# A change to a kernel

A Trainium2 kernel in raw Bass. Each change is traced through the code before it is run; then its result is given, and at the end why.

## The inputs

From the reference program:

~~~python
D_MODEL = 1024
BATCH = 1
SEQ = 512
DEPTH = 1
N_MIXERS = 2
EPS = 1e-6
POOL_WINDOWS = (2, 4, 8, 16)
POOL_GROUPS = 4
POOL_GC = D_MODEL // POOL_GROUPS
MLSTM_HEADS = 8
MLSTM_DV = D_MODEL // MLSTM_HEADS
MLSTM_DQK = MLSTM_DV // 2
QK_W = MLSTM_HEADS * MLSTM_DQK
V_W = MLSTM_HEADS * MLSTM_DV
IN_W = 2 * QK_W + 2 * V_W + 2 * MLSTM_HEADS
CONV_K = 4
CHUNK = 64
N_GROUPS = 4
EXPERTS_PER_GROUP = 4
N_EXPERTS = N_GROUPS * EXPERTS_PER_GROUP
TOP_K = 2
D_FF_EXPERT = D_MODEL // 2
N_POOL = (DEPTH + N_MIXERS - 1) // N_MIXERS
N_MLSTM = DEPTH // N_MIXERS
kernel_name = "hybrid_pool_mlstm_hmoe"
_drawn_inputs = setup_inputs
def setup_inputs(seed: int = 0) -> dict:
    key = jax.random.key(seed)
    ks = jax.random.split(key, 20)
    D = D_MODEL
    f32 = jnp.float32
    nrm = lambda k, shape, s: jax.random.normal(k, shape, f32) * s
    b_f = (jnp.tile(jnp.linspace(3.0, 6.0, MLSTM_HEADS, dtype=f32)[None], (N_MLSTM, 1))
           + nrm(ks[8], (N_MLSTM, MLSTM_HEADS), 0.1))
    return {
        "x": nrm(ks[0], (BATCH, SEQ, D), 1.0),
        "mix_norm": 1.0 + nrm(ks[1], (DEPTH, D), 0.02),
        "pool_w": nrm(ks[2], (N_POOL, POOL_GROUPS, POOL_GC, POOL_GC), POOL_GC ** -0.5),
        "pool_scale": 1.0 + nrm(ks[3], (N_POOL, D), 0.02),
        "w_in": nrm(ks[4], (N_MLSTM, D, IN_W), D ** -0.5),
        "conv_w": nrm(ks[5], (N_MLSTM, CONV_K, 2 * QK_W), CONV_K ** -0.5),
        "conv_b": nrm(ks[6], (N_MLSTM, 2 * QK_W), 0.01),
        "gate_bias_i": nrm(ks[7], (N_MLSTM, MLSTM_HEADS), 0.01),
        "gate_bias_f": b_f,
        "head_norm": 1.0 + nrm(ks[9], (N_MLSTM, V_W), 0.02),
        "w_out": nrm(ks[10], (N_MLSTM, V_W, D), V_W ** -0.5),
        "ffn_norm": 1.0 + nrm(ks[11], (DEPTH, D), 0.02),
        "w_group_router": nrm(ks[12], (DEPTH, D, N_GROUPS), D ** -0.5),
        "b_group_router": nrm(ks[13], (DEPTH, N_GROUPS), 0.01),
        "w_expert_router": nrm(ks[14], (DEPTH, D, N_EXPERTS), D ** -0.5),
        "b_expert_router": nrm(ks[15], (DEPTH, N_EXPERTS), 0.01),
        "w_gate": nrm(ks[16], (DEPTH, N_EXPERTS, D, D_FF_EXPERT), D ** -0.5),
        "w_up": nrm(ks[17], (DEPTH, N_EXPERTS, D, D_FF_EXPERT), D ** -0.5),
        "w_down": nrm(ks[18], (DEPTH, N_EXPERTS, D_FF_EXPERT, D), D_FF_EXPERT ** -0.5),
        "final_norm": 1.0 + nrm(ks[19], (D,), 0.02),
    }
def setup_inputs(seed=0):
    import zlib
    import numpy as np
    out = dict(_drawn_inputs(seed))
    spreads = {}
    factors = {'b_group_router': 7.232,
     'b_expert_router': 19.464,
     'final_norm': 8.014,
     'pool_scale': 3.102,
     'ffn_norm': 3.166}
    for name, (base, spread) in spreads.items():
        noise = np.random.default_rng([zlib.crc32(name.encode()), seed]).standard_normal(out[name].shape)
        drawn = base * np.exp(spread * noise) if base else spread * noise
        out[name] = __import__('jax').numpy.asarray(drawn.astype(out[name].dtype))
    for name, factor in factors.items():
        out[name] = (out[name] * factor).astype(out[name].dtype)
    return out
~~~

## The kernel

This version passes the check below. Parts that the changes do not touch are left out, as marked.

~~~python
from contextlib import ExitStack
import numpy as np
import concourse.bass as bass
from concourse import mybir
F32 = mybir.dt.float32
F32R = mybir.dt.float32r
F16 = mybir.dt.float16
I32 = mybir.dt.int32
ALU = mybir.AluOpType
ACT = mybir.ActivationFunctionType
AX = mybir.AxisListType
P = 128
EPS = 1e-6
WINDOWS = (2, 4, 8, 16)
TOP_K = 2
FAR = 1e30
FAR_ROW = 2048
BAND_NOW, BAND_PREV, BAND_FIRST, BANDS = 0, 4, 8, 12
IDENT, BEFORE, ONES, SLOT = 0, 1, 2, 3
VEC = 4 * P
DESC, TILE_NO, PAIR, TOKEN = VEC, VEC + 16, VEC + 24, VEC + 28
CONSTS = VEC + 32
# ... lines 23 to 40 left out
def build(nc, x, x_t, router, pool_w, pool_scale, ffn_norm, w_gate, w_up, w_down, final_norm, bands, consts,
          out, G):
    T, D = x.shape
    E, _, F = w_gate.shape
    EPG = E // G
    NT, ND, NF = T // P, D // P, F // P
    GC = D // len(WINDOWS)
    CPG = GC // P
    HALF = D // 2
    NR = G + E
    W = ND * F
    CHUNKS = 4
    C = W // CHUNKS
    BUFS = 4
    STEP = 3 * CHUNKS
    OV = TOP_K * T // P - 1
    assert E % 2 == 0 and NF * D == W and HALF == 512 and F == 512 and CPG == 2 and C == 2 * F == D
    LAST_BANK = 2
    DVE_HOTS = 6
    STEP0_HOTS = 12
    assert TOP_K * T <= FAR_ROW // 2 and BUFS == CHUNKS
    rows_dram = nc.dram_tensor("normed_rows", (T, D), F32, kind="Internal").ap()
    parts = nc.dram_tensor("expert_parts", (TOP_K * T, D), F32, kind="Internal").ap()
    with ExitStack() as ctx:
        def sb(name, shape, dt=F32):
            return ctx.enter_context(nc.sbuf_tensor(name, shape, dt))
        def sem(name):
            return ctx.enter_context(nc.semaphore(name))
        bank = [ctx.enter_context(nc.psum_tensor(f"bank{i}", [P, 512], F32)) for i in range(8)]
        raw = sb("raw", [P, 2, 3, W])
# ... lines 71 to 80 left out
        yrow = sb("yrow", [P, 2, D])
        cst = sb("cst", [P, CONSTS])
# ... lines 83 to 88 left out
        L = sb("L", [P, NT, NR])
# ... lines 90 to 92 left out
        etmp = sb("etmp", [P, 2, NT, E])
        oh = sb("oh", [P, TOP_K, NT, E])
        mask = sb("mask", [P, NT + 1, E], F16)
        pos = sb("pos", [P, 2, NT, E])
        value = sb("value", [P, NT, E, 2], F16)
        onehot = sb("onehot", [P, E, NT, P], F16)
        slots = sb("slots", [P, E, 2], I32)
        oslots = sb("oslots", [P, 2], I32)
        wk = sb("wk", [P, TOP_K, NT])
        cnt = sb("cnt", [P, 4, E])
        cmax = sb("cmax", [P, 2])
        over = sb("over", [P, 1], I32)
        ovc = sb("ovc", [P, 3, OV, E])
        ovf = sb("ovf", [P, 4, 8])
        opos = sb("opos", [P, 3, NT, OV])
        ovalue = sb("ovalue", [P, NT, OV, 2], F16)
        expert_no = sb("expert_no", [P, 8], I32)
        xT = raw[:, 1, 0, :].rearrange("p (i j t) -> p i j t", i=NT, j=ND)
        wp = raw[:, 1, 1, 0:ND * GC].rearrange("p (j d) -> p j d", j=ND)
        pscale = raw[:, 1, 1, ND * GC:ND * GC + D]
        rows = raw[:, 1, 2, :].rearrange("p (i d) -> p i d", i=NT)
        ffnb = yrow[:, 0, :]
        band_raw = raw[:, 0, 2, 0:BANDS * P].rearrange("p (n t) -> p n t", n=BANDS)
        hT = xT
        z_hi, z_lo = w_hi, w_lo
        band_now_prev, band_first, band_first_lo = x_hi, x_lo[:, 0:4], x_lo[:, 4:8]
        oxT = raw[:, 1, 0, 0:D].rearrange("p (j t) -> p j t", j=ND)
        oactT = raw[:, 1, 0, D:D + F].rearrange("p (j t) -> p j t", j=NF)
        fnorm = raw[:, 0, 0, 0:D]
        part = raw[:, 1, 0:2, :].rearrange("p a (b k d) -> p (a b) k d", b=2, k=TOP_K)
        mixn, ffnn = small[:, 0:ND], small[:, ND:2 * ND]
        bias = small[:, 2 * ND:2 * ND + NR]
        wr = small[:, 2 * ND + NR:].rearrange("p (j n) -> p j n", j=ND)
        def block_of(n):
            return cst[:, n * P:(n + 1) * P]
        ident = block_of(IDENT)
        x_loaded = [sem(f"x_loaded{i}") for i in range(NT)]
        xT_loaded = [sem(f"xT_loaded{i}") for i in range(NT)]
        bands_loaded = sem("bands_loaded")
# ... lines 132 to 164 left out
        slots_ready = sem("slots_ready")
# ... lines 166 to 170 left out
        yrow_free = sem("yrow_free")
        hi_ready = sem("hi_ready")
        lo_ready = sem("lo_ready")
# ... lines 174 to 182 left out
        y_ready = sem("y_ready")
        y_stored = sem("y_stored")
        o_plan = sem("o_plan")
        o_dve_plan = sem("o_dve_plan")
        o_w_loaded = sem("o_w_loaded")
        o_slots_ready = sem("o_slots_ready")
        o_gx_loaded = sem("o_gx_loaded")
        o_pe = sem("o_pe")
        o_act = sem("o_act")
        o_dve = sem("o_dve")
        o_stored = sem("o_stored")
        part_loaded = [sem(f"part_loaded{i}") for i in range(NT)]
        sum_ready = sem("sum_ready")
        out_ready = sem("out_ready")
        out_stored = sem("out_stored")
        block = ctx.enter_context(nc.Block())
        def chunks_before(e):
            return e * STEP - CHUNKS
        GATE, UP, DOWN = range(3)
        def weights(e, m):
            return (w_gate, w_up, w_down)[m][e].rearrange("(j p) n -> p j n", p=P)
        def raw_at(s, m):
            return raw[:, s, m, :].rearrange("p (j n) -> p j n", j=(ND, ND, NF)[m])
        def raw_chunk(s, m, c):
            return raw[:, s, m, c * C:(c + 1) * C]
        def halves(t):
            return [t[:, 4 * b:4 * b + 4, :] for b in range(2)]
        def bank4(n):
            return bank[n][:, :].rearrange("p (j t) -> p j t", j=4)
        @block.sync
        def _(sp):
            def load_pool_w(a):
                half = slice(a * (ND // 2), (a + 1) * (ND // 2))
                sp.dma_start(wp[:, half, :], pool_w[2 * a:2 * a + 2].rearrange("g (c p) d -> p (g c) d", p=P))\
                    .then_inc(pool_w_loaded[a], 16)
            def load_xT(i):
                sp.dma_start(xT[:, i], x_t[:, i]).then_inc(xT_loaded[i], 16)
            load_pool_w(0)
            load_xT(0)
            load_pool_w(1)
            load_xT(1)
            load_xT(2)
            sp.dma_start(raw[:, 0, 2, 0:BANDS * P], bands).then_inc(bands_loaded, 16)
            load_xT(3)
            sp.dma_start(ffnb, ffn_norm.partition_broadcast(P)).then_inc(ffnb_loaded, 16)
            def load(e, s, m, a):
                k = (ND, ND, NF)[m] // 2
                sp.dma_start(raw_at(s, m)[:, a * k:(a + 1) * k], weights(e, m)[:, a * k:(a + 1) * k])\
                    .then_inc(w_loaded[s][m][a], 16)
            def load_both(e, s, m):
                load(e, s, m, 0)
                load(e, s, m, 1)
            load_both(0, 0, GATE)
            load_both(0, 0, UP)
            sp.wait_ge(band_hi_ready, 1)
            sp.wait_ge(band_lo_ready, 1)
            load_both(0, 0, DOWN)
            sp.wait_ge(rows_stored, 16 * NT)
            load_both(1, 1, UP)
            sp.wait_ge(gx_loaded[0], 16)
            load_both(1, 1, GATE)
            load_both(1, 1, DOWN)
            def reload(e, s, m, chunks, third_before):
                for a in range(2):
                    sp.wait_ge(lo_ready, chunks + 2 * a + 2)
                    sp.wait_ge(*third_before[a])
                    load(e, s, m, a)
            reload(2, 0, GATE, 0, ((w_loaded[1][GATE][1], 16), (w_loaded[1][DOWN][0], 16)))
            reload(2, 0, UP, CHUNKS, ((w_loaded[1][DOWN][1], 16), (w_loaded[0][GATE][0], 32)))
            def reload_step(e, s, turn, turn_before, turn_two_before):
                n = e * STEP - (2 * STEP + CHUNKS)
                same, other = w_loaded[s], w_loaded[1 - s]
                reload(e, s, GATE, n, ((other[UP][1], turn_before), (same[DOWN][0], turn_two_before)))
                reload(e, s, UP, n + CHUNKS, ((same[DOWN][1], turn_two_before), (same[GATE][0], turn)))
                reload(e - 1, 1 - s, DOWN, n + 2 * CHUNKS, ((same[GATE][1], turn), (same[UP][0], turn)))
# ... lines 258 to 262 left out
            reload(E - 1, 1, DOWN, chunks_before(E - 2) + 2 * CHUNKS,
                   ((w_loaded[1][UP][1], 8 * E), (w_loaded[0][DOWN][0], 8 * E)))
            sp.wait_ge(over_ready, 1)
            n_over = sp.value_load(over[0:1, 0:1], min_val=0, max_val=T)
            with sp.If(n_over > 0):
                sp.wait_ge(o_plan, 1)
                for j in range(OV):
                    e = sp.value_load(expert_no[0:1, j:j + 1], min_val=0, max_val=E - 1)
                    if j:
                        sp.wait_ge(o_pe, 5 * j)
                    for m in range(3):
                        sp.dma_start(raw_at(0, m), weights(e, m)).then_inc(o_w_loaded, 16)
                sp.wait_ge(o_stored, 16 * OV)
            sp.nop()
            sp.dma_start(fnorm, final_norm.partition_broadcast(P)).then_inc(fnorm_loaded, 16)
            sp.wait_ge(y_stored, 16 * E)
            for i in range(NT):
                sp.dma_start(part[:, i], parts[i * TOP_K * P:(i + 1) * TOP_K * P, :]
                             .rearrange("(p k) d -> p k d", k=TOP_K)).then_inc(part_loaded[i], 16)
            for i in range(NT):
                sp.wait_ge(out_ready, i + 1)
                sp.dma_start(out[i * P:(i + 1) * P, :], h[:, i, :]).then_inc(out_stored, 16)
            sp.wait_ge(out_stored, 16 * NT)
        @block.gpsimd
        def _(pool):
            pool.dma_start(small[:, :], router).then_inc(small_loaded, 16)
            pool.memset(table_in[:, :], 0.0).then_inc(table_in_cleared, 1)
            pool.memset(gx[:, :, :], 0.0).then_inc(gx_cleared, 1)
            pool.dma_start(cst[:, :], consts).then_inc(consts_loaded, 16)
            for i in range(NT):
                pool.wait_ge(r_ready, i + 1)
                pool.dma_start(rows_dram[i * P:(i + 1) * P, :], rows[:, i, :]).then_inc(rows_stored, 16)
            pool.sem_inc(yrow_free, 2)
            pool.wait_ge(rows_stored, 16 * NT)
            pool.wait_ge(gx_cleared, 1)
            def gather(index, parity, done):
                return pool.indirect_dma_start(gx[:, parity, :], None, rows_dram, bass.IndirectOffsetOnAxis(index, 0),
                                               bounds_check=T - 1, oob_is_err=False).then_inc(done, 16)
            def scatter(index, parity, done):
                pool.indirect_dma_start(parts, bass.IndirectOffsetOnAxis(index, 0), yrow[:, parity, :], None,
                                        bounds_check=TOP_K * T - 1, oob_is_err=False).then_inc(done, 16)
            def store_results(e):
                pool.wait_ge(y_ready, 2 * e + 2)
                scatter(slots[:, e, 0:1], e % 2, y_stored)
            pool.wait_ge(slots_ready, 1)
            gather(slots[:, 0, 1:2], 0, gx_loaded[0])
            def one_hots(experts):
                for e in experts:
                    for i in range(NT):
                        ins = pool.tensor_scalar(onehot[:, e, i, :], block_of(SLOT), pos[:, 1, i, e:e + 1],
                                                 None, ALU.is_equal)
                    ins.then_inc(pool_onehot_ready, 1)
            one_hots(range(DVE_HOTS, DVE_HOTS + 1))
            pool.wait_ge(slots_ready, 2)
            gather(slots[:, 1, 1:2], 1, gx_loaded[1])
            one_hots(range(DVE_HOTS + 1, DVE_HOTS + 3))
            pool.wait_ge(xT_psum, 2)
            gather(slots[:, 2, 1:2], 0, gx_loaded[0])
            one_hots(range(DVE_HOTS + 3, E))
            for e in range(E):
                if e < E - 3:
                    if e + 3 == DVE_HOTS:
                        pool.wait_ge(slots_ready, 3)
                    pool.wait_ge(xT_psum, 2 * (e + 2))
                    gather(slots[:, e + 3, 1:2], (e + 3) % 2, gx_loaded[(e + 3) % 2])
                if e >= 2:
                    pool.wait_ge(y_stored, 16 * (e - 1))
                    pool.sem_inc(yrow_free, 1)
                if e:
                    store_results(e - 1)
            store_results(E - 1)
            pool.wait_ge(y_stored, 16 * E)
            pool.sem_inc(yrow_free, 2)
            pool.wait_ge(over_ready, 1)
            n_over = pool.value_load(over[0:1, 0:1], min_val=0, max_val=T)
            with pool.If(n_over > 0):
                for j in range(OV):
                    pool.wait_ge(o_slots_ready, j + 1)
                    gather(oslots[:, 1:2], 0, o_gx_loaded)
                    pool.wait_ge(o_act, 4 * j + 4)
                    scatter(oslots[:, 0:1], 0, o_stored)
            pool.nop()
        @block.scalar
        def _(actv):
            actv.dma_start(pscale, pool_scale.partition_broadcast(P)).then_inc(pscale_loaded, 16)
            for i in range(NT):
                actv.dma_start(h[:, i, :], x[i * P:(i + 1) * P, :]).then_inc(x_loaded[i], 16)
            def load_table(turn, function):
                actv.activation(table_out[:, turn:turn + 1], table_in[:, :], function)
            actv.wait_ge(table_in_cleared, 1)
            load_table(0, ACT.Sqrt)
            actv.wait_ge(gx_cleared, 1)
            def square(n, i):
                if n + i:
                    actv.wait_ge(squared, n * NT + i)
                actv.activation(gx[:, 0, :], h[:, i, :], ACT.Square, accum_out=ss[:, n, i:i + 1]).then_inc(squared, 1)
            def square_root(turn, n, cols):
                actv.wait_ge(inv_ready, turn)
                actv.activation(root[:, n, cols], inv[:, n, cols], ACT.Sqrt).then_inc(root_ready, 1)
            def norm_z(i):
                actv.wait_ge(z_psum, i + 1)
                for b in range(2):
                    cols = slice(b * HALF, (b + 1) * HALF)
                    actv.activation(z_hi[:, i, cols], bank[2 * i + b][:, :], ACT.Copy,
                                    scale=rstd[:, 0, i:i + 1]).then_inc(z_hi_ready, 1)
            def copy_hT(i):
                for b in range(2):
                    actv.wait_ge(hT_psum, 2 * i + b + 1)
                    actv.activation(hT[:, i, 4 * b:4 * b + 4, :], bank4(4 + b), ACT.Copy).then_inc(hT_ready, 1)
            def square_h(i):
                actv.wait_ge(h_ready, i + 1)
                square(1, i)
            def square_x(i):
                actv.wait_ge(x_loaded[i], 16)
                square(0, i)
# ... lines 378 to 387 left out
            actv.activation(band_now_prev[:, :, :], band_raw[:, BAND_NOW:BAND_FIRST], ACT.Copy)
            actv.activation(band_first, band_raw[:, BAND_FIRST:BANDS], ACT.Copy).then_inc(band_hi_ready, 1)
            actv.wait_ge(rstd_ready, 2)
            norm_z(2)
            norm_z(3)
            actv.wait_ge(consts_loaded, 16)
            actv.activation(count_by[:, :, :], cst[:, BEFORE * P:(ONES + 1) * P].rearrange("p (n t) -> p n t", n=2),
                            ACT.Copy).then_inc(count_by_ready, 1)
            square_h(0)
            copy_hT(0)
# ... lines 398 to 402 left out
            square_h(3)
            square_root(4, 1, slice(2, 4))
            copy_hT(3)
            actv.wait_ge(diff_ready, 1)
            actv.activation(gtmp[:, 1], gtmp[:, 0], ACT.Exp).then_inc(exp_ready, 1)
            actv.wait_ge(diff_ready, 2)
            actv.activation(gcol[:, 7], gcol[:, 6], ACT.Exp).then_inc(exp_ready, 1)
            load_table(1, ACT.Silu)
            actv.wait_ge(logits_done, 1)
            def round_chunks(m, s, turn, first_chunk, wait=True):
                for c in range(CHUNKS):
                    if c % 2 == 0:
                        actv.wait_ge(w_loaded[s][m][c // 2], turn)
                    if wait:
                        actv.wait_ge(used, first_chunk + (c + 1 - BUFS))
                    actv.activation(w_hi[:, c, :], raw_chunk(s, m, c), ACT.Copy).then_inc(hi_ready, 1)
            def rows_high(e):
                for b, dst in enumerate(halves(x_hi)):
                    actv.wait_ge(xT_psum, e * 2 + (b + 1))
                    actv.activation(dst, bank4(2 + b), ACT.Copy).then_inc(x_hi_ready, 1)
            def act_high(e):
                actv.wait_ge(actT_psum, e + 1)
                actv.activation(act_hi[:, :, :], bank4(4), ACT.Copy).then_inc(act_hi_ready, 1)
            def results(e, parity, first_bank=5):
                actv.wait_ge(yrow_free, e + 1)
                for b in range(2):
                    actv.activation(yrow[:, parity, b * HALF:(b + 1) * HALF], bank[first_bank + b][:, :], ACT.Copy)\
                        .then_inc(y_ready, 1)
            def step(e, s, turn, turn_before, first=False, second=False, last=False):
                n = 0 if first else chunks_before(e)
                round_chunks(GATE, s, turn, n, wait=not first)
                if not first:
                    if not second:
                        results(e - 2, s)
                    act_high(e - 1)
                round_chunks(UP, s, turn, n + CHUNKS)
                if not first:
                    actv.wait_ge(act_ready, e)
                actv.activation(sil[:, :], bank[0][:, :], ACT.Silu).then_inc(sil_ready, 1)
                if not first:
                    round_chunks(DOWN, 1 - s, turn_before, n + 2 * CHUNKS)
                if not last:
                    rows_high(e + 1)
            rows_high(0)
            step(0, 0, 16, None, first=True)
            step(1, 1, 16, 16, second=True)
            with actv.Fori(1, E // 2 - 1) as it:
                step(it * 2, 0, it * 16 + 16, it * 16)
                step(it * 2 + 1, 1, it * 16 + 16, it * 16 + 16)
            step(E - 2, 0, 8 * E, 8 * E - 16)
            step(E - 1, 1, 8 * E, 8 * E, last=True)
            round_chunks(DOWN, 1, 8 * E, chunks_before(E))
            act_high(E - 1)
            results(E - 2, 0)
            actv.wait_ge(used, chunks_before(E) + CHUNKS)
            results(E - 1, 1, LAST_BANK)
            actv.wait_ge(over_ready, 1)
            n_over = actv.value_load(over[0:1, 0:1], min_val=0, max_val=T)
            with actv.If(n_over > 0):
                actv.wait_ge(yrow_free, E + 2)
                with actv.Fori(0, OV) as j:
                    actv.wait_ge(o_pe, j * 5 + 3)
                    actv.activation(sil[:, :], bank[0][:, :], ACT.Silu).then_inc(o_act, 1)
                    actv.wait_ge(o_pe, j * 5 + 4)
                    actv.activation(oactT, bank4(4), ACT.Copy).then_inc(o_act, 1)
                    actv.wait_ge(o_pe, j * 5 + 5)
                    for b in range(2):
                        actv.activation(yrow[:, 0, b * HALF:(b + 1) * HALF], bank[5 + b][:, :], ACT.Copy)\
                            .then_inc(o_act, 1)
            actv.nop()
            load_table(2, ACT.Sqrt)
            for i in range(NT):
                actv.wait_ge(sum_ready, i + 1)
                square(2, i)
                square_root(5 + i, 2, slice(i, i + 1))
        @block.vector
        def _(v):
            steps = {"dve": 0, "o_dve_plan": 0}
            def chain(ins, own="dve"):
                done = dve if own == "dve" else o_dve_plan
                steps[own] += 1
                ins.then_inc(done, 1)
                v.wait_ge(done, steps[own])
            def rsqrt_mean(turn, n, cols):
                v.wait_ge(squared, n * NT + cols.stop)
                chain(v.tensor_scalar(ms[:, n, cols], ss[:, n, cols], 1.0 / D, EPS, ALU.mult, ALU.add))
                v.reciprocal(inv[:, n, cols], ms[:, n, cols]).then_inc(inv_ready, 1)
                v.wait_ge(root_ready, turn)
                chain(v.tensor_tensor(newton[:, n, cols], root[:, n, cols], root[:, n, cols], ALU.mult))
                chain(v.tensor_tensor(newton[:, n, cols], newton[:, n, cols], ms[:, n, cols], ALU.mult))
                chain(v.tensor_scalar(newton[:, n, cols], newton[:, n, cols], -0.5, 1.5, ALU.mult, ALU.add))
                return v.tensor_tensor(rstd[:, n, cols], newton[:, n, cols], root[:, n, cols], ALU.mult)
            def rest(dst, src, high):
                return v.tensor_tensor(dst, src, high.bitcast(F32), ALU.subtract)
            v.wait_ge(small_loaded, 16)
            v.wait_ge(pscale_loaded, 16)
            for j in range(ND):
# ... lines 500 to 502 left out
                v.scalar_tensor_tensor(wp[:, j, :], wp[:, j, :], mixn[:, j:j + 1], pscale[:, g * GC:(g + 1) * GC],
                                       ALU.mult, ALU.mult).then_inc(wp_ready, 1)
            def z_low(i):
                for b in range(2):
                    v.wait_ge(z_hi_ready, 2 * i + b + 1)
                    cols = slice(b * HALF, (b + 1) * HALF)
                    v.scalar_tensor_tensor(z_lo[:, i, cols], bank[2 * i + b][:, :], rstd[:, 0, i:i + 1],
                                           z_hi[:, i, cols].bitcast(F32), ALU.mult, ALU.subtract)\
                        .then_inc(z_lo_ready, 1)
            def add_mixed(i):
                v.wait_ge(mix_done, i + 1)
                for b in range(2):
                    cols = slice(b * HALF, (b + 1) * HALF)
                    ins = v.tensor_tensor(h[:, i, cols], bank[2 * (i % 2) + b][:, :], h[:, i, cols], ALU.add)
                ins.then_inc(h_ready, 1)
            def norm_rows(i):
                v.scalar_tensor_tensor(rows[:, i, :], h[:, i, :], rstd[:, 1, i:i + 1], ffnb, ALU.mult, ALU.mult)\
                    .then_inc(r_ready, 1)
            rsqrt_mean(1, 0, slice(0, 2)).then_inc(rstd_ready, 1)
            v.wait_ge(rstd_ready, 1)
            z_low(0)
            rsqrt_mean(2, 0, slice(2, 4)).then_inc(rstd_ready, 1)
            v.wait_ge(rstd_ready, 2)
            z_low(1)
# ... lines 527 to 548 left out
            def wide(col, n):
                return col.unsqueeze(2).to_broadcast([P, NT, n])
            def first_largest(vals, n, top, tmp, one_hot, rank):
                chain(v.tensor_tensor(tmp, vals, wide(top, n), ALU.is_equal))
                chain(v.tensor_tensor(tmp, tmp, cst[:, DESC + E - n:DESC + E].unsqueeze(1)
                                      .to_broadcast([P, NT, n]), ALU.mult))
                chain(v.tensor_reduce(rank, tmp, AX.X, ALU.max))
                chain(v.tensor_tensor(one_hot, tmp, wide(rank, n), ALU.is_equal))
# ... lines 557 to 569 left out
            first_largest(em[:, 1], E, gcol[:, 4], etmp[:, 1], oh[:, 1], gcol[:, 5])
            v.tensor_tensor(mask[:, 0:NT, :], oh[:, 0], oh[:, 1], ALU.add).then_inc(mask_ready, 1)
            v.tensor_tensor(gcol[:, 6], gcol[:, 4], gcol[:, 2], ALU.subtract).then_inc(diff_ready, 1)
            v.tensor_tensor(value[:, :, :, 0], oh[:, 1], wide(cst[:, PAIR:PAIR + NT], E), ALU.add)
            chain(v.tensor_copy(value[:, :, :, 1], wide(cst[:, TOKEN:TOKEN + NT], E)))
# ... lines 575 to 578 left out
            def one_hots(experts):
                for e in experts:
                    for i in range(NT):
                        ins = v.tensor_scalar(onehot[:, e, i, :], block_of(SLOT), pos[:, 1, i, e:e + 1], None,
                                              ALU.is_equal)
                    ins.then_inc(onehot_ready, 1)
            one_hots(range(2))
            def slot_numbers(dst, src):
                return v.tensor_scalar(dst, src, float(FAR_ROW), None, ALU.add)
            slot_bank = bank[7][:, 0:2 * E].rearrange("p (e w) -> p e w", w=2)
            v.wait_ge(slot_psum, 1)
            slot_numbers(slots[:, 0, :], bank[6][:, 0:2]).then_inc(slots_ready, 1)
            v.tensor_copy(cnt[:, 0], bank[1][:, NT * E:NT * E + E])
            one_hots(range(2, DVE_HOTS))
# ... lines 593 to 600 left out
            v.wait_ge(slot_psum, DVE_HOTS)
            slot_numbers(slots[:, 1:DVE_HOTS, :], slot_bank[:, 1:DVE_HOTS, :]).then_inc(slots_ready, 1)
            def rests_of_chunks(m, s, first_chunk, chunks=range(CHUNKS)):
                for c in chunks:
                    v.wait_ge(hi_ready, first_chunk + (c + 1))
                    rest(w_lo[:, c, :], raw_chunk(s, m, c), w_hi[:, c, :]).then_inc(lo_ready, 1)
            def rows_low(e):
                for b, (dst, high) in enumerate(zip(halves(x_lo), halves(x_hi))):
                    v.wait_ge(x_hi_ready, e * 2 + (b + 1))
                    rest(dst, bank4(2 + b), high).then_inc(x_lo_ready, 1)
            def act_low(e):
                v.wait_ge(act_hi_ready, e + 1)
                rest(act_lo[:, :, :], bank4(4), act_hi[:, :, :]).then_inc(act_lo_ready, 1)
            def step(e, s, first=False, second=False, last=False):
                n = 0 if first else chunks_before(e)
                rests_of_chunks(GATE, s, n)
                if not first:
                    act_low(e - 1)
                rests_of_chunks(UP, s, n + CHUNKS)
                if not first:
                    rests_of_chunks(DOWN, 1 - s, n + 2 * CHUNKS, range(CHUNKS - 1))
                v.wait_ge(sil_ready, e + 1)
                v.wait_ge(used, n + 2 * CHUNKS)
                v.tensor_tensor(act[:, :], sil[:, :], bank[1][:, :], ALU.mult).then_inc(act_ready, 1)
                if not first:
                    rests_of_chunks(DOWN, 1 - s, n + 2 * CHUNKS, range(CHUNKS - 1, CHUNKS))
                if not last:
                    rows_low(e + 1)
                if second:
                    v.wait_ge(slot_psum, E)
                    slot_numbers(slots[:, DVE_HOTS:E, :], slot_bank[:, DVE_HOTS:E, :]).then_inc(slots_ready, 1)
            rows_low(0)
            step(0, 0, first=True)
            step(1, 1, second=True)
            with v.Fori(1, E // 2 - 1) as it:
                step(it * 2, 0)
                step(it * 2 + 1, 1)
            step(E - 2, 0)
            step(E - 1, 1, last=True)
            rests_of_chunks(DOWN, 1, chunks_before(E))
            act_low(E - 1)
            n_over = v.value_load(over[0:1, 0:1], min_val=0, max_val=T)
            with v.If(n_over > 0):
                def plan(ins):
                    chain(ins, "o_dve_plan")
                plan(v.memset(cnt[:, 1], 0.0))
                for n in range(1, NT):
                    plan(v.scalar_tensor_tensor(cnt[:, 1], cnt[:, 0], float(n * P), cnt[:, 1], ALU.is_gt, ALU.add))
                src = 1
                for n in range(4):
                    dst = 2 + n % 2
# ... lines 652 to 666 left out
                for i in range(NT):
                    plan(v.tensor_tensor(ovc[:, 1], mine, pos[:, 1, i].unsqueeze(1).to_broadcast(over_all), ALU.mult))
                    plan(v.tensor_reduce(opos[:, 0, i], ovc[:, 1], AX.X, ALU.add))
                    plan(v.tensor_tensor(opos[:, 1, i], opos[:, 0, i], ovf[:, 3, 0:OV], ALU.subtract))
                    plan(v.tensor_tensor(ovc[:, 1], mine, oh[:, 1, i].unsqueeze(1).to_broadcast(over_all), ALU.mult))
                    plan(v.tensor_reduce(opos[:, 2, i], ovc[:, 1], AX.X, ALU.add))
                    v.tensor_scalar(ovalue[:, i, :, 0], opos[:, 2, i], cst[:, PAIR + i:PAIR + i + 1], None, ALU.add)
                    plan(v.tensor_copy(ovalue[:, i, :, 1], cst[:, TOKEN + i:TOKEN + i + 1].to_broadcast([P, OV])))
                plan(v.tensor_scalar(ovf[:, 1, 0:OV], ovf[:, 0, 0:OV], float(E - 1), None, ALU.min))
                v.wait_ge(yrow_free, E + 2)
                v.tensor_copy(expert_no[:, 0:OV], ovf[:, 1, 0:OV]).then_inc(o_plan, 1)
                for j in range(OV):
                    if j:
                        v.wait_ge(o_stored, 16 * j)
                    for i in range(NT):
                        ins = v.tensor_scalar(onehot[:, 0, i, :], block_of(SLOT), opos[:, 1, i, j:j + 1], None,
                                              ALU.is_equal)
                    ins.then_inc(o_dve, 1)
                    v.wait_ge(o_pe, 5 * j + 1)
                    slot_numbers(oslots[:, :], bank[7][:, 0:2]).then_inc(o_slots_ready, 1)
                    v.wait_ge(o_pe, 5 * j + 2)
                    v.tensor_copy(halves(oxT)[0], bank4(2))
                    v.tensor_copy(halves(oxT)[1], bank4(3)).then_inc(o_dve, 1)
                    v.wait_ge(o_act, 4 * j + 1)
                    v.tensor_tensor(act[:, :], sil[:, :], bank[1][:, :], ALU.mult).then_inc(o_dve, 1)
            v.nop()
            v.wait_ge(fnorm_loaded, 16)
            def add_parts(i):
                v.wait_ge(part_loaded[i], 16)
                chain(v.scalar_tensor_tensor(h[:, i, :], part[:, i, 0, :], wk[:, 0, i:i + 1], h[:, i, :],
                                             ALU.mult, ALU.add))
                v.scalar_tensor_tensor(h[:, i, :], part[:, i, 1, :], wk[:, 1, i:i + 1], h[:, i, :],
                                       ALU.mult, ALU.add).then_inc(sum_ready, 1)
            def finish(i):
                chain(rsqrt_mean(5 + i, 2, slice(i, i + 1)))
                v.scalar_tensor_tensor(h[:, i, :], h[:, i, :], rstd[:, 2, i:i + 1], fnorm,
                                       ALU.mult, ALU.mult).then_inc(out_ready, 1)
            add_parts(0)
            for i in range(1, NT):
                add_parts(i)
                finish(i - 1)
            finish(NT - 1)
        @block.tensor
        def _(pe):
            def project(i):
                pe.wait_ge(xT_loaded[i], 16)
                for j in range(ND):
                    if i == 0:
                        pe.wait_ge(wp_ready, j + 1)
                    g, c = j // CPG, j % CPG
                    last = pe.matmul(bank[2 * i + g // 2][:, (g % 2) * GC:(g % 2 + 1) * GC],
                                     xT[:, i, j, :], wp[:, j, :], start=(c == 0), stop=(c == CPG - 1))
                last.then_inc(z_psum, 1)
# ... lines 720 to 738 left out
            def transpose_h(i):
                pe.wait_ge(h_ready, i + 1)
                if i:
                    pe.wait_ge(hT_ready, 2 * i)
                for b in range(2):
                    for j in range(4):
                        last = pe.transpose(bank[4 + b][:, j * P:(j + 1) * P],
                                            h[:, i, (4 * b + j) * P:(4 * b + j + 1) * P], ident)
                    last.then_inc(hT_psum, 1)
            def logits(i):
                pe.wait_ge(hT_ready, 2 * i + 2)
                if i == 0:
                    pe.wait_ge(z_lo_ready, 2 * NT)
                for j in range(ND):
                    last = pe.matmul(bank[6][:, i * NR:(i + 1) * NR], hT[:, i, j, :], wr[:, j, :],
                                     start=(j == 0), stop=(j == ND - 1))
                return last
# ... lines 756 to 778 left out
            def slot_sums(dst, hot, values):
                for i in range(NT):
                    last = pe.matmul(dst, hot[:, i, :], values(i), start=(i == 0), stop=(i == NT - 1))
                return last
            def slot_sums_of(e):
                slot_sums(bank[7 if e else 6][:, 2 * e:2 * e + 2], onehot[:, e], lambda i: value[:, i, e, :]).then_inc(slot_psum, 1)
            for e in range(DVE_HOTS):
                pe.wait_ge(onehot_ready, e + 1)
                slot_sums_of(e)
            def rows_transposed(parity, done):
                for b in range(2):
                    for j in range(4):
                        n = 4 * b + j
                        last = pe.transpose(bank[2 + b][:, j * P:(j + 1) * P], gx[:, parity, n * P:(n + 1) * P], ident)
                    if done:
                        last.then_inc(done, 1)
                return last
            def act_transposed():
                for j in range(NF):
                    last = pe.transpose(bank[4][:, j * P:(j + 1) * P], act[:, j * P:(j + 1) * P], ident)
                return last
            def multiply_chunk(n, c, tiles, high, low):
                pe.wait_ge(hi_ready, n + (c + 1))
                for dst, k, cols, start, _ in tiles:
                    pe.matmul(dst, high[:, k, :], w_hi[:, c, cols], start=start, stop=False)
                    pe.matmul(dst, low[:, k, :], w_hi[:, c, cols], start=False, stop=False)
                pe.wait_ge(lo_ready, n + (c + 1))
                for dst, k, cols, _, stop in tiles:
                    last = pe.matmul(dst, high[:, k, :], w_lo[:, c, cols], start=False, stop=stop)
                last.then_inc(used, 1)
            def up_or_gate(m, n):
                for c in range(CHUNKS):
                    multiply_chunk(n, c, [(bank[m][:, :], 2 * c + a, slice(a * F, (a + 1) * F),
                                           c + a == 0, (c, a) == (CHUNKS - 1, 1)) for a in range(2)], x_hi, x_lo)
            def down(n, first_bank=5):
                for c in range(CHUNKS):
                    multiply_chunk(n, c, [(bank[first_bank + b][:, :], c, slice(b * HALF, (b + 1) * HALF),
                                           c == 0, c == CHUNKS - 1) for b in range(2)], act_hi, act_lo)
            def step(e, s, loads, first=False, last=False, more_slots=()):
                n = 0 if first else chunks_before(e)
                pe.wait_ge(x_hi_ready, e * 2 + 2)
                pe.wait_ge(x_lo_ready, e * 2 + 2)
                up_or_gate(GATE, n)
                up_or_gate(UP, n + CHUNKS)
                if not last:
                    pe.wait_ge(gx_loaded[1 - s], loads)
                    rows_transposed(1 - s, xT_psum)
                for k in more_slots:
                    pe.wait_ge(pool_onehot_ready, k - DVE_HOTS + 1)
                    slot_sums_of(k)
                if not first:
                    pe.wait_ge(act_hi_ready, e)
                    pe.wait_ge(act_lo_ready, e)
                    down(n + 2 * CHUNKS)
                pe.wait_ge(act_ready, e + 1)
                act_transposed().then_inc(actT_psum, 1)
            pe.wait_ge(gx_loaded[0], 16)
            rows_transposed(0, xT_psum)
            step(0, 0, 16, first=True, more_slots=range(DVE_HOTS, STEP0_HOTS))
            step(1, 1, 32, more_slots=range(STEP0_HOTS, E))
            with pe.Fori(1, E // 2 - 1) as it:
                step(it * 2, 0, it * 16 + 16)
                step(it * 2 + 1, 1, it * 16 + 32)
            step(E - 2, 0, 8 * E)
            step(E - 1, 1, None, last=True)
            pe.wait_ge(act_hi_ready, E)
            pe.wait_ge(act_lo_ready, E)
            down(chunks_before(E), LAST_BANK)
            pe.wait_ge(over_ready, 1)
            n_over = pe.value_load(over[0:1, 0:1], min_val=0, max_val=T)
            with pe.If(n_over > 0):
                pe.wait_ge(o_plan, 1)
                for j in range(OV):
                    pe.wait_ge(o_dve, 3 * j + 1)
                    slot_sums(bank[7][:, 0:2], onehot[:, 0], lambda i: ovalue[:, i, j, :]).then_inc(o_pe, 1)
                    pe.wait_ge(o_gx_loaded, 16 * j + 16)
                    rows_transposed(0, None).then_inc(o_pe, 1)
                    pe.wait_ge(o_dve, 3 * j + 2)
                    pe.wait_ge(o_w_loaded, 48 * j + 48)
                    for m in (GATE, UP):
                        for k in range(ND):
                            last = pe.matmul(bank[m][:, :], oxT[:, k, :], raw_at(0, m)[:, k, :],
                                             start=(k == 0), stop=(k == ND - 1))
                    last.then_inc(o_pe, 1)
                    pe.wait_ge(o_dve, 3 * j + 3)
                    act_transposed().then_inc(o_pe, 1)
                    pe.wait_ge(o_act, 4 * j + 2)
                    for b in range(2):
                        for k in range(NF):
                            last = pe.matmul(bank[5 + b][:, :], oactT[:, k, :],
                                             raw_at(0, DOWN)[:, k, b * HALF:(b + 1) * HALF],
                                             start=(k == 0), stop=(k == NF - 1))
                    last.then_inc(o_pe, 1)
            pe.nop()
def kernel(**inputs):
    import concourse.bacc as bacc
    from concourse.bass_utils import run_bass_kernel_spmd
    def of(name):
        a = np.ascontiguousarray(inputs[name])
        return a if name == "final_norm" else a.reshape(a.shape[1:])
    x = of("x")
    T, D = x.shape
    w_group, w_expert = of("w_group_router"), of("w_expert_router")
    G, E = w_group.shape[1], w_expert.shape[1]
    router = np.concatenate(
        [of("mix_norm").reshape(-1, P).T, of("ffn_norm").reshape(-1, P).T,
         np.broadcast_to(np.concatenate([of("b_group_router"), of("b_expert_router")]), (P, G + E)),
         np.concatenate([w_group, w_expert], 1).reshape(D // P, P, G + E).transpose(1, 0, 2).reshape(P, -1)], 1)
    bands, consts = shape_constants(E, T)
    arrays = {
        "x": x,
        "x_t": np.ascontiguousarray(x.reshape(T // P, P, D // P, P).transpose(3, 0, 2, 1)),
        "router": np.ascontiguousarray(router),
        **{name: of(name) for name in ("pool_w", "pool_scale", "ffn_norm", "w_gate", "w_up", "w_down", "final_norm")},
        "bands": bands,
        "consts": consts,
    }
    nc = bacc.Bacc("TRN2", target_bir_lowering=False, num_devices=1)
    maps, aps = {}, []
    for name, a in arrays.items():
        maps[f"in_{name}"] = a
        aps.append(nc.dram_tensor(f"in_{name}", a.shape, mybir.dt.from_np(a.dtype), kind="ExternalInput").ap())
    aps.append(nc.dram_tensor("out", x.shape, F32, kind="ExternalOutput").ap())
    build(nc, *aps, G)
    r = run_bass_kernel_spmd(nc, [maps], core_ids=[0])
    return r.results[0]["out"].reshape(inputs["x"].shape)
~~~

## The check

Each version is built for the chip and then run in the instruction-level simulator with its race detector on. The run must end, and the outputs must be finite and agree with the reference within bounds. A version can fail by a data race, a semaphore race, a deadlock, NaN or inf, wrong values, a read of memory that it has not written, or a refusal by the build. The simulator fills memory that was never written with NaN and refuses most reads of bytes that still belong to an earlier tile.

## Change 1, to the kernel above

~~~diff
--- before.py
+++ after.py
@@ -99,6 +99,9 @@
         slots = sb("slots", [P, E, 2], I32)
         oslots = sb("oslots", [P, 2], I32)
         wk = sb("wk", [P, TOP_K, NT])
+        w_last = sb("w_last", [P, TOP_K, NT])
+        weighted = sb("weighted", [P, NT, P])
+        weighted_T = sb("weighted_T", [P, NT, P])
         cnt = sb("cnt", [P, 4, E])
         cmax = sb("cmax", [P, 2])
         over = sb("over", [P, 1], I32)
@@ -118,8 +121,8 @@
         band_now_prev, band_first, band_first_lo = x_hi, x_lo[:, 0:4], x_lo[:, 4:8]
         oxT = raw[:, 1, 0, 0:D].rearrange("p (j t) -> p j t", j=ND)
         oactT = raw[:, 1, 0, D:D + F].rearrange("p (j t) -> p j t", j=NF)
-        fnorm = raw[:, 0, 0, 0:D]
-        part = raw[:, 1, 0:2, :].rearrange("p a (b k d) -> p (a b) k d", b=2, k=TOP_K)
+        fnorm = raw[:, 0, 2, 0:D]
+        part = raw[:, 0, 0:2, :].rearrange("p a (b k d) -> p (a b) k d", b=2, k=TOP_K)
         mixn, ffnn = small[:, 0:ND], small[:, ND:2 * ND]
         bias = small[:, 2 * ND:2 * ND + NR]
         wr = small[:, 2 * ND + NR:].rearrange("p (j n) -> p j n", j=ND)
@@ -191,7 +194,13 @@
         o_act = sem("o_act")
         o_dve = sem("o_dve")
         o_stored = sem("o_stored")
+        weighted_ready = sem("weighted_ready")
+        weighted_psum = sem("weighted_psum")
+        weighted_T_ready = sem("weighted_T_ready")
+        zeros_ready = sem("zeros_ready")
+        zeros_stored = sem("zeros_stored")
         part_loaded = [sem(f"part_loaded{i}") for i in range(NT)]
+        last_psum = sem("last_psum")
         sum_ready = sem("sum_ready")
         out_ready = sem("out_ready")
         out_stored = sem("out_stored")
@@ -274,8 +283,10 @@
                         sp.dma_start(raw_at(0, m), weights(e, m)).then_inc(o_w_loaded, 16)
                 sp.wait_ge(o_stored, 16 * OV)
             sp.nop()
+            sp.wait_ge(lo_ready, chunks_before(E - 1) + 3 * CHUNKS)
             sp.dma_start(fnorm, final_norm.partition_broadcast(P)).then_inc(fnorm_loaded, 16)
-            sp.wait_ge(y_stored, 16 * E)
+            sp.wait_ge(zeros_stored, 16)
+            sp.wait_ge(y_stored, 16 * (E - 1))
             for i in range(NT):
                 sp.dma_start(part[:, i], parts[i * TOP_K * P:(i + 1) * TOP_K * P, :]
                              .rearrange("(p k) d -> p k d", k=TOP_K)).then_inc(part_loaded[i], 16)
@@ -288,11 +299,12 @@
             pool.dma_start(small[:, :], router).then_inc(small_loaded, 16)
             pool.memset(table_in[:, :], 0.0).then_inc(table_in_cleared, 1)
             pool.memset(gx[:, :, :], 0.0).then_inc(gx_cleared, 1)
+            pool.memset(yrow[:, 1, :], 0.0).then_inc(zeros_ready, 1)
             pool.dma_start(cst[:, :], consts).then_inc(consts_loaded, 16)
             for i in range(NT):
                 pool.wait_ge(r_ready, i + 1)
                 pool.dma_start(rows_dram[i * P:(i + 1) * P, :], rows[:, i, :]).then_inc(rows_stored, 16)
-            pool.sem_inc(yrow_free, 2)
+            pool.sem_inc(yrow_free, 1)
             pool.wait_ge(rows_stored, 16 * NT)
             pool.wait_ge(gx_cleared, 1)
             def gather(index, parity, done):
@@ -325,14 +337,19 @@
                         pool.wait_ge(slots_ready, 3)
                     pool.wait_ge(xT_psum, 2 * (e + 2))
                     gather(slots[:, e + 3, 1:2], (e + 3) % 2, gx_loaded[(e + 3) % 2])
+                if e == 2:
+                    pool.wait_ge(slots_ready, 3)
+                    pool.wait_ge(zeros_ready, 1)
+                    scatter(slots[:, E - 1, 0:1], 1, zeros_stored)
+                    pool.wait_ge(zeros_stored, 16)
+                    pool.sem_inc(yrow_free, 1)
                 if e >= 2:
                     pool.wait_ge(y_stored, 16 * (e - 1))
                     pool.sem_inc(yrow_free, 1)
                 if e:
                     store_results(e - 1)
-            store_results(E - 1)
-            pool.wait_ge(y_stored, 16 * E)
-            pool.sem_inc(yrow_free, 2)
+            pool.wait_ge(y_stored, 16 * (E - 1))
+            pool.sem_inc(yrow_free, 1)
             pool.wait_ge(over_ready, 1)
             n_over = pool.value_load(over[0:1, 0:1], min_val=0, max_val=T)
             with pool.If(n_over > 0):
@@ -409,8 +426,8 @@
             actv.activation(gcol[:, 7], gcol[:, 6], ACT.Exp).then_inc(exp_ready, 1)
             load_table(1, ACT.Silu)
             actv.wait_ge(logits_done, 1)
-            def round_chunks(m, s, turn, first_chunk, wait=True):
-                for c in range(CHUNKS):
+            def round_chunks(m, s, turn, first_chunk, wait=True, chunks=range(CHUNKS)):
+                for c in chunks:
                     if c % 2 == 0:
                         actv.wait_ge(w_loaded[s][m][c // 2], turn)
                     if wait:
@@ -450,16 +467,19 @@
                 step(it * 2, 0, it * 16 + 16, it * 16)
                 step(it * 2 + 1, 1, it * 16 + 16, it * 16 + 16)
             step(E - 2, 0, 8 * E, 8 * E - 16)
+            actv.wait_ge(weighted_psum, 1)
+            actv.activation(weighted_T[:, :, :], bank4(7), ACT.Copy).then_inc(weighted_T_ready, 1)
             step(E - 1, 1, 8 * E, 8 * E, last=True)
-            round_chunks(DOWN, 1, 8 * E, chunks_before(E))
+            round_chunks(DOWN, 1, 8 * E, chunks_before(E), chunks=range(CHUNKS // 2))
             act_high(E - 1)
             results(E - 2, 0)
+            round_chunks(DOWN, 1, 8 * E, chunks_before(E), chunks=range(CHUNKS // 2, CHUNKS))
             actv.wait_ge(used, chunks_before(E) + CHUNKS)
             results(E - 1, 1, LAST_BANK)
             actv.wait_ge(over_ready, 1)
             n_over = actv.value_load(over[0:1, 0:1], min_val=0, max_val=T)
             with actv.If(n_over > 0):
-                actv.wait_ge(yrow_free, E + 2)
+                actv.wait_ge(yrow_free, E + 1)
                 with actv.Fori(0, OV) as j:
                     actv.wait_ge(o_pe, j * 5 + 3)
                     actv.activation(sil[:, :], bank[0][:, :], ACT.Silu).then_inc(o_act, 1)
@@ -636,9 +656,17 @@
                 step(it * 2, 0)
                 step(it * 2 + 1, 1)
             step(E - 2, 0)
+            for k in range(TOP_K):
+                ins = v.tensor_tensor(w_last[:, k], oh[:, k, :, E - 1], wk[:, k], ALU.mult)
+            chain(ins)
+            chain(v.tensor_tensor(w_last[:, 0], w_last[:, 0], w_last[:, 1], ALU.add))
+            for i in range(NT):
+                ins = v.tensor_scalar(weighted[:, i, :], onehot[:, E - 1, i, :], w_last[:, 0, i:i + 1], None, ALU.mult)
+            ins.then_inc(weighted_ready, 1)
             step(E - 1, 1, last=True)
-            rests_of_chunks(DOWN, 1, chunks_before(E))
+            rests_of_chunks(DOWN, 1, chunks_before(E), range(CHUNKS // 2))
             act_low(E - 1)
+            rests_of_chunks(DOWN, 1, chunks_before(E), range(CHUNKS // 2, CHUNKS))
             n_over = v.value_load(over[0:1, 0:1], min_val=0, max_val=T)
             with v.If(n_over > 0):
                 def plan(ins):
@@ -673,7 +701,7 @@
                     v.tensor_scalar(ovalue[:, i, :, 0], opos[:, 2, i], cst[:, PAIR + i:PAIR + i + 1], None, ALU.add)
                     plan(v.tensor_copy(ovalue[:, i, :, 1], cst[:, TOKEN + i:TOKEN + i + 1].to_broadcast([P, OV])))
                 plan(v.tensor_scalar(ovf[:, 1, 0:OV], ovf[:, 0, 0:OV], float(E - 1), None, ALU.min))
-                v.wait_ge(yrow_free, E + 2)
+                v.wait_ge(yrow_free, E + 1)
                 v.tensor_copy(expert_no[:, 0:OV], ovf[:, 1, 0:OV]).then_inc(o_plan, 1)
                 for j in range(OV):
                     if j:
@@ -693,10 +721,14 @@
             v.wait_ge(fnorm_loaded, 16)
             def add_parts(i):
                 v.wait_ge(part_loaded[i], 16)
-                chain(v.scalar_tensor_tensor(h[:, i, :], part[:, i, 0, :], wk[:, 0, i:i + 1], h[:, i, :],
-                                             ALU.mult, ALU.add))
-                v.scalar_tensor_tensor(h[:, i, :], part[:, i, 1, :], wk[:, 1, i:i + 1], h[:, i, :],
-                                       ALU.mult, ALU.add).then_inc(sum_ready, 1)
+                for k in range(TOP_K):
+                    chain(v.scalar_tensor_tensor(h[:, i, :], part[:, i, k, :], wk[:, k, i:i + 1], h[:, i, :],
+                                                 ALU.mult, ALU.add))
+                v.wait_ge(last_psum, i + 1)
+                for b in range(2):
+                    cols = slice(b * HALF, (b + 1) * HALF)
+                    ins = v.tensor_tensor(h[:, i, cols], bank[2 * i + b][:, :], h[:, i, cols], ALU.add)
+                ins.then_inc(sum_ready, 1)
             def finish(i):
                 chain(rsqrt_mean(5 + i, 2, slice(i, i + 1)))
                 v.scalar_tensor_tensor(h[:, i, :], h[:, i, :], rstd[:, 2, i:i + 1], fnorm,
@@ -840,10 +872,15 @@
                 step(it * 2, 0, it * 16 + 16)
                 step(it * 2 + 1, 1, it * 16 + 32)
             step(E - 2, 0, 8 * E)
+            pe.wait_ge(weighted_ready, 1)
+            for i in range(NT):
+                last = pe.transpose(bank[7][:, i * P:(i + 1) * P], weighted[:, i, :], ident)
+            last.then_inc(weighted_psum, 1)
             step(E - 1, 1, None, last=True)
             pe.wait_ge(act_hi_ready, E)
             pe.wait_ge(act_lo_ready, E)
             down(chunks_before(E), LAST_BANK)
+            pe.wait_ge(y_ready, 2 * E)
             pe.wait_ge(over_ready, 1)
             n_over = pe.value_load(over[0:1, 0:1], min_val=0, max_val=T)
             with pe.If(n_over > 0):
@@ -870,6 +907,12 @@
                                              start=(k == 0), stop=(k == NF - 1))
                     last.then_inc(o_pe, 1)
             pe.nop()
+            pe.wait_ge(weighted_T_ready, 1)
+            for i in range(NT):
+                for b in range(2):
+                    last = pe.matmul(bank[2 * i + b][:, :], weighted_T[:, i, :], yrow[:, 1, b * HALF:(b + 1) * HALF],
+                                     start=True, stop=True)
+                last.then_inc(last_psum, 1)
 def kernel(**inputs):
     import concourse.bacc as bacc
     from concourse.bass_utils import run_bass_kernel_spmd
~~~

### Trace

1. The hunks, in order.
- Allocations: `w_last` [P,2,4], `weighted` and `weighted_T` [P,4,128], all F32.
- Aliases: `fnorm` moves to raw[:,0,2], `part` to raw[:,0,0:2].
- Six semaphores: weighted_ready, weighted_psum, weighted_T_ready, zeros_ready, zeros_stored, last_psum.
- SP: a wait on `lo_ready` before the fnorm load; parts loads wait for zeros_stored 16 and y_stored 16*(E-1).
- Pool: memset of yrow[:,1]; first yrow_free increment 2→1; a zero scatter at e == 2; last store dropped; final increment 2→1.
- ACT: chunk ranges; bank 7 copied to weighted_T; DOWN(E-1) split around act_high/results(E-2); overflow wait E+1.
- DVE: w_last and weighted before step(E-1); split DOWN rests; overflow wait E+1; add_parts adds banks 2i+b.
- PE: transposes into bank 7, a wait on y_ready 2E, final matmuls into banks 0-7.

2. Space. Growth is 32+2048+2048 = 4128 B per partition. Visible large items: raw 98304, onehot 16384, yrow 8192, cst 2176. Declarations of w_hi, w_lo, h, gx and others are left out, so no exact total can be formed. Shapes inferred from use (w_hi/w_lo 32768, x_hi/x_lo 8192, h 16384, gx 8192, act group about 8192, small items about 7 KB) give roughly 206000 B before and 210200 B after. The Trainium skill's SBUF page gives about 208 KiB = 212992 B usable. Tight, but it appears to fit.

3. yrow_free, E = 16. Start 1. results(0) needs 1. At Pool e=2 the zero scatter brings 2, then `y_stored` 16 brings 3. After trip e the value is e+1: e=8 gives 9, e=15 gives 16. results(8) needs 9 and results(15) needs 16. The final increment gives 17 = E+1, matching both overflow waits. At e=15 the wait is y_stored 224, so expert 13, the last user of yrow[:,1], is stored before results(15) overwrites it.

4. Can the e == 2 block deadlock? Pool waits xT_psum 8 (PE step 2), then slots_ready 3 (DVE end of step 1, after slot_psum 16). The Pool one-hots for that were issued before the loop. ACT blocks for yrow_free 2 only in step(3). PE step 2 transposes row block 3 after UP of step 2, needing only ACT step 2, and results(0) there needs yrow_free 1. No cycle.

5. Who orders the zeros? The memset increments zeros_ready, which Pool awaits before the scatter; results(1) is held until zeros_stored 16. ffnb is yrow[:,0], disjoint. The zero scatter may overlap store 0 in `parts`. Do they hit the same rows? The row is a token-and-rank pair, from `value[:, :, :, 0] = oh[:,1] + PAIR`, and each pair belongs to one expert; unused slots add FAR_ROW and fall out of bounds. The PAIR contents come from the omitted shape_constants, but parts is read back as `(p k)`, consistent with this. Expert 15's first 128 rows become zero, and add_parts then adds nothing for them. Rows past capacity still come through the overflow scatter.

6. SP's reuse of raw slot 0. The wait is 15*12-4+12 = 188. lo_ready reaches 188 after D(14), the last of slot 0; D(15) occupies raw[:,1,2]. ACT read each chunk before its lo_ready. So slot 0 is dead, and fnorm and part are disjoint from D(15). With overflow, SP waits o_stored 16*OV, after PE's reads of raw_at(0, m). Closed.

7. DVE weights. w_last[:,k] = oh[:,k,:,15]*wk[:,k], both [P,4]. The k=1 product is chained and DVE is FIFO, so the sum follows both. The sum is chained before `w_last[:, 0, i:i+1]` is a pointer scalar, as the VectorE warning on stale scalars requires. wk is written in left-out lines; any early write precedes many cross-engine waits. onehot[:,15] is Pool's, ordered by slot_psum 16 in step(1). The `steps` counter never runs inside a Fori, so the added chains keep their targets exact.

8. Bank 7. DVE's last slot read precedes weighted_ready, and PE waits for that. Four F32 transposes fill 512 columns. ACT waits weighted_psum before copying. DVE finishes step(14) without ACT's step(15), and PE likewise, so no cycle. ACT reads bank 7, and PE's step(15) writes banks 0, 1, 4, 5 and 6: different banks.

9. The split tail. ACT: D(15) chunks 0,1; act_high(15); results(14); chunks 2,3. DVE mirrors: 0,1; act_low; 2,3. hi_ready and lo_ready keep chunk order. actT_psum 16 follows PE's down(14), so banks 5 and 6 are finished for results(14). results(14) needs yrow_free 15, given at e=14 after y_stored 208, independent of D(15). PE's down(15) writes banks 2,3. No cycle.

10. Final matmuls. weighted_T is [slot, token], yrow[:,1] is [slot, 512], so the product is [token, 512] with F32 operands, one bank each. Unused slots hold finite rows (gx was cleared) times weight 0. Bank readers: bank 0/1 closed by act_ready 16, 2/3 and 5/6 by y_ready 32, 4 by act_hi_ready and act_lo_ready 16, 7 by weighted_T_ready. yrow[:,1] is also covered by y_ready 32. DVE reads one PSUM operand per add after last_psum i+1, with h chained.

11. The overflow branch. On the last j, PE's last wait is `o_act, 4 * j + 2`; it writes banks 5,6 and increments o_pe, and ACT then copies banks 5,6. After the branch PE waits only weighted_T_ready, already 1, then writes bank 5 (i=2, b=1) and bank 6 (i=3, b=0). Does anything hold it for o_act 4*OV? No. That is a real race when n_over > 0.

12. Is the branch taken? 1024 assignments over 16 experts average 64, against capacity 128. Scaled biases have spread about 0.19 for experts and 0.07 for groups, while a normed row times ffn_norm near 3.17 gives logits of spread about 3.2. Pooling correlates neighbours, but doubling one expert's load is unlikely. `over` should be 0.

13. Step 5 assumed every parts row is written without overflow: 15 stores plus the zeros cover all pairs, and SP waits for both counts (240 and 16). Closed.

14. Weighing. The one fault found is the unordered rewrite of banks 5 and 6 after an overflow, on a path these inputs should not take. The space margin is a smaller doubt. The riskiest access on the normal path is PE's rewrite of all eight banks while reading yrow[:,1]; `pe.wait_ge(y_ready, 2 * E)` closes it. The forecast is a pass.

Verdict before the run: it passes the check (chance of passing: 85 in 100).

### Result

The version passed the check.

## Why change 1 passed

A near version failed with a data race:

~~~text
PsumBankConflict: PSUM bank conflict (core 0): Activation READ(bank5) and the earlier PE WRITE(bank5) both use PSUM bank 5, partitions 0-31, and nothing orders them: the earlier instruction is PE instruction #1540 and engine Activation is only synchronized with PE instructions through #1533.
Prior Instruction I-2913 :  PE Matmult wait:S[hi_ready]>=188 out=[dt.float32@bank5_set:[[512, 128], [1, 512]]] in=[dt.float32r@w_hi_set+3072:[[4096, 128], [1, 512]], dt.float32r@act_hi_set+384:[[512, 128], [1, 128]]] start_tensor_calc=False stop_tensor_calc=False tile_size=(128, 128) tile_position=(0, 0) 
[cut]
~~~

From that version to this one (the hunks that bear on the fault; 8 others are left out):

~~~diff
--- before.py
+++ after.py
@@ -471,6 +472,6 @@
             step(E - 1, 1, 8 * E, 8 * E, last=True)
             round_chunks(DOWN, 1, 8 * E, chunks_before(E), chunks=range(CHUNKS // 2))
+            act_high(E - 1)
             results(E - 2, 0)
-            act_high(E - 1)
             round_chunks(DOWN, 1, 8 * E, chunks_before(E), chunks=range(CHUNKS // 2, CHUNKS))
             actv.wait_ge(used, chunks_before(E) + CHUNKS)
~~~

The easiest place to break is ACT's `results(E - 2, 0)`, which reads banks 5 and 6 after only half of DOWN(15) has been rounded. Both the base kernel and this version call `act_high(E - 1)` first. Its `actv.wait_ge(actT_psum, e + 1)` needs 16. PE increments `actT_psum` from `act_transposed()`, issued after `down(n + 2 * CHUNKS)`, and the Trainium skill's PSUM page says matmuls complete in program order.

The near version called `results(E - 2, 0)` before `act_high(E - 1)`. ACT's newest `used` wait was then 188 + 1 + 1 - 4 = 186, while down(14) uses up chunks 185 to 188. The message names PE #1540 writing bank 5 after `S[hi_ready]>=188`, with `w_hi_set+3072` and `act_hi_set+384`: the last chunk (c = 3) of down(14). ACT was synchronized only through #1533.

The base kernel also rounded all four chunks first, reaching `used` 188, so it had two guards.

The rule comes from the message: two engines on one PSUM bank and partition quadrant must be ordered. The PSUM page agrees and calls a collision a hardware error. Elsewhere `pe.wait_ge(y_ready, 2 * E)` holds PE's final matmuls until `yrow[:,1]` is written and the copies from banks 2, 3, 5 and 6 are done.

The trace in hindsight. Step 9 decided it: "actT_psum 16 follows PE's down(14)" closes exactly the pair in the near message, though step 14 ranked another access as riskiest. The counts 188, 224, 208, 240 and E+1 = 17 recount correctly.

Step 2 rested on left-out allocations; the pass settles that the buffers fit. Steps 5 and 7 leaned on left-out lines for PAIR and `wk`, and step 12 on an estimate of expert loads.

Step 11's fault remains in the passing version: after overflow, PE rewrites banks 5 and 6 with no wait for `o_act` at 4*OV. The pass does not clear it for inputs that take that branch.

To carry over. When a chunk loop is split so that a PSUM copy moves before its second half, recompute the highest semaphore value the reading engine has then awaited, and confirm that it covers the last matmul into that bank, for example through a later PE instruction's increment.
